# A change to a kernel

A Trainium2 kernel in raw Bass. Each change is traced through the code before it is run; then its result is given, and at the end why.

## The inputs

From the reference program:

~~~python
D_MODEL = 1024
BATCH = 1
SEQ = 512
DEPTH = 2
DEC_BATCH = 1
DEC_SEQ = 32
PAST_LEN = 256
CHUNK = 64
N_A_LAYERS = DEPTH // 2
N_B_LAYERS = DEPTH - N_A_LAYERS
CONV_CH = D_MODEL
CONV_WIDTH = 31
N_HEADS = 16
QK_NOPE = 64
QK_ROPE = 32
V_HEAD = 64
KV_LORA = 256
Q_LORA = 512
ROPE_THETA = 10000.0
QBLOCK = 128
NORM_EPS = 1e-6
ATTN_SCALE = 1.0 / math.sqrt(QK_NOPE + QK_ROPE)
kernel_name = 'yoco_conformer_conv_mla_stream_step'
_drawn_inputs = setup_inputs
def setup_inputs(seed: int = 0) -> dict:
    key = jax.random.key(seed)
    ks = jax.random.split(key, 24)
    f32 = jnp.float32
    nrm = lambda k, shape, fan: jax.random.normal(k, shape, f32) * (fan ** -0.5)
    gain = lambda k, shape: 1.0 + 0.05 * jax.random.normal(k, shape, f32)
    small = lambda k, shape: 0.02 * jax.random.normal(k, shape, f32)
    return {
        'x_prompt': jax.random.normal(ks[0], (BATCH, SEQ, D_MODEL), f32),
        'x_sample': jax.random.normal(ks[1], (DEC_BATCH, DEC_SEQ, D_MODEL), f32),
        'state_conv': jax.random.normal(ks[2], (N_A_LAYERS, DEC_BATCH, CONV_WIDTH - 1, CONV_CH), f32),
        'cache_kv_latent': jax.random.normal(ks[3], (DEC_BATCH, PAST_LEN, KV_LORA), f32),
        'cache_k_rope': jax.random.normal(ks[4], (DEC_BATCH, PAST_LEN, QK_ROPE), f32),
        'g_pre': gain(ks[5], (DEPTH, D_MODEL)),
        'g_post': gain(ks[6], (DEPTH, D_MODEL)),
        'w_a_in': nrm(ks[7], (N_A_LAYERS, D_MODEL, 3 * CONV_CH), D_MODEL),
        'w_a_dw': nrm(ks[8], (N_A_LAYERS, CONV_WIDTH, CONV_CH), CONV_WIDTH),
        'b_a_dw': small(ks[9], (N_A_LAYERS, CONV_CH)),
        'g_a_ln': gain(ks[10], (N_A_LAYERS, CONV_CH)),
        'b_a_ln': small(ks[11], (N_A_LAYERS, CONV_CH)),
        'w_a_out': nrm(ks[12], (N_A_LAYERS, CONV_CH, D_MODEL), CONV_CH),
        'g_kv_in': gain(ks[13], (D_MODEL,)),
        'w_kv_a': nrm(ks[14], (D_MODEL, KV_LORA + QK_ROPE), D_MODEL),
        'g_kv_a': gain(ks[15], (KV_LORA,)),
        'w_kv_b': nrm(ks[16], (KV_LORA, N_HEADS * (QK_NOPE + V_HEAD)), KV_LORA),
        'w_b_in': nrm(ks[17], (N_B_LAYERS, D_MODEL, Q_LORA + N_HEADS * V_HEAD), D_MODEL),
        'g_q_a': gain(ks[18], (N_B_LAYERS, Q_LORA)),
        'w_q_b': nrm(ks[19], (N_B_LAYERS, Q_LORA, N_HEADS * (QK_NOPE + QK_ROPE)), Q_LORA),
        'w_b_out': nrm(ks[20], (N_B_LAYERS, N_HEADS * V_HEAD, D_MODEL), N_HEADS * V_HEAD),
    }
def setup_inputs(seed=0):
    import zlib
    import numpy as np
    out = dict(_drawn_inputs(seed))
    spreads = {}
    factors = {}
    for name, (base, spread) in spreads.items():
        noise = np.random.default_rng([zlib.crc32(name.encode()), seed]).standard_normal(out[name].shape)
        drawn = base * np.exp(spread * noise) if base else spread * noise
        out[name] = __import__('jax').numpy.asarray(drawn.astype(out[name].dtype))
    for name, factor in factors.items():
        out[name] = (out[name] * factor).astype(out[name].dtype)
    return out
~~~

## The kernel

This version passes the check below. Parts that the changes do not touch are left out, as marked.

~~~python
from contextlib import ExitStack
import concourse.bass as bass
from concourse import mybir
F32 = mybir.dt.float32
F32R = mybir.dt.float32r
BF16 = mybir.dt.bfloat16
ALU = mybir.AluOpType
ACT = mybir.ActivationFunctionType
AX_X = mybir.AxisListType.X
P = 128
D = 1024
KD = D // P
SEQ, DEC, PAST = 512, 32, 256
T = SEQ + DEC
HB = T // 2
NB = 2
LORA = 256
KL = LORA // P
QL = 512
KQ = QL // P
HEADS, NOPE, ROPE, VH = 16, 64, 32, 64
# ... lines 22 to 25 left out
WIDTH = 31
HIST = WIDTH - 1
VCOLS = HIST + SEQ + HIST + DEC
CCOLS = VCOLS - HIST
CHUNK = 64
EPS = 1e-6
SCALE = 1.0 / float(NOPE + ROPE) ** 0.5
NEG = -1e30
MROWS = SEQ // P
QK = NOPE + ROPE + MROWS
STAGES = 5
# ... lines 37 to 43 stand in the diff
GLU_AHEAD = (0, 3, 6, 6, 6, 6, 15)
YMEAN, YSQ = (7, 4), (0, 1)
def folds(j):
    return 2 * j
U_IN = 0
U_AO = U_IN + 8 * KD
U_KV = U_AO + 2 * KD
U_Q = U_KV + KD
# ... lines 52 to 54 left out
U_BO = U_G + NG * GU
UNITS = U_BO + 2 * KD
FINAL_DVE, FINAL_POOL = ((0, 1, 2, 3), (4, 5, 6, 7, 3)), ((4, 5, 6, 7), (0, 1, 2))
Y_ORDER = ((0, 4, 1, 5, 2, 3, 6, 7), (4, 0, 5, 6, 1, 7, 3, 2))
F_EVACS = 12
# ... lines 60 to 66 stand in the diff
ZTASK = TASKS3.index(("z", 0, 0))
# ... lines 68 to 74 stand in the diff
    eng = {"rope": "dve", "nope": "act", "k": ("act", "dve")[half], "v": ("dve", "act")[m % 2]}[kind]
    return kind, m, half, eng
GTASKS = [group_task(*t) for t in (
    ("rope", 2, 0), ("rope", 2, 1), ("nope", 0, 0), ("k", 0, 0), ("v", 0), ("nope", 0, 1), ("v", 1), ("nope", 1, 0),
    ("nope", 1, 1), ("v", 2), ("k", 0, 1), ("v", 3), ("k", 1, 0), ("v", 4), ("k", 1, 1), ("v", 5), ("v", 6))]
# ... lines 80 to 122 left out
V_DW = 32
V_BDW = V_DW + 8 * WIDTH
# ... lines 125 to 128 left out
def unit_cols(u):
    if u < U_AO:
        return 384
    if U_KV <= u < U_Q:
# ... lines 133 to 136 left out
def unit_gain(u):
    if U_KV <= u < U_Q:
        return V_KVIN + (u - U_KV)
# ... lines 140 to 142 left out
def build(nc, x_t, state_t, ckv_t, ckr_t, w_in, w_ao, w_kv, w_bi, w_qb, w_kb, w_bo, vecs_d, cc_d, ss_d, krs_d,
          y_out, conv_out, c_out, kr_out):
    ctx = ExitStack()
    with ctx:
        def sem(name):
            return ctx.enter_context(nc.semaphore(name))
        def keep(name, shape, dt=F32, side="left"):
            return ctx.enter_context(nc.sbuf_tensor(name, shape, dt, side=side))
        def region(side, *specs):
            st = ExitStack()
            return st, [st.enter_context(nc.sbuf_tensor(n, s, d, side=side)) for n, s, d in specs]
        xT = keep("xT", [P, KD, T])
        zs = keep("zs", [P, KD, T])
# ... lines 156 to 159 left out
        ss = keep("ss", [P, T])
# ... lines 161 to 164 left out
        mean_b = keep("mean_b", [P, T])
        rstd_b = keep("rstd_b", [P, T])
        var_b = keep("var_b", [P, T])
# ... lines 168 to 171 left out
        sq = keep("sq", [P, 4, HB], F32, "right")
        left, (act_hi, act_lo, rtop_hi, rtop_lo) = region(
            "left", ("act_hi", [P, KD, T], F32R), ("act_lo", [P, KD, T], F32R),
            ("rtop_hi", [P, 8, 512], F32R), ("rtop_lo", [P, 8, 512], F32R))
        right, (y, v, sig, prod, part, ysums, state) = region(
            "right", ("y", [P, KD, T], F32), ("v", [P, 2, VCOLS], F32), ("sig", [P, T], F32),
# ... lines 178 to 183 stand in the diff
        c_lo = keep("c_lo", [P, KL, KEYS], F32R, "right")
        right, (qa, cf, kr_ps) = region("right", ("qa", [P, KQ, T], F32), ("cf", [P, KL, KEYS], F32),
                                        ("kr_ps", [2 * ROPE, HB], F32))
        right.close()
        left.close()
        left, (kT, probs, qT, vt, ident) = region(
# ... lines 190 to 192 left out
        right, (pT, rope_a, rope_r) = region(
            "right", ("pT", [P, 2, 512], F32), ("rope_a", [P, 2, HB], F32), ("rope_r", [P, 2, T], F32))
        right.close()
        left.close()
        right, (fsq,) = region("right", ("fsq", [P, NB, 6, HB], F32))
        right.close()
        left, (o_hi, btop_hi, o_lo, btop_lo) = region(
            "left", ("o_hi", [P, KD, T], F32R), ("btop_hi", [P, 8, 512], F32R),
# ... lines 201 to 207 stand in the diff
        acc = [flat[:, 4 * 512 + CCOLS * i:4 * 512 + CCOLS * i + CCOLS] for i in range(2)]
        x_in = [sem(f"x_in{i}") for i in range(4)]
        vecs_in, tables_in, state_in = sem("vecs_in"), sem("tables_in"), sem("state_in")
        cache_in, c_stored = sem("cache_in"), sem("c_stored")
        stage_in = [sem(f"stage_in{i}") for i in range(STAGES)]
        conv_out_done, rope_moved, krows_in, outs_done = (
            sem("conv_out_done"), sem("rope_moved"), sem("krows_in"), sem("outs_done"))
        hi_done = sem("hi_done")
        xsq_done, uhi_done = sem("xsq_done"), sem("uhi_done")
        sqrt_done = sem("sqrt_done")
        sig_done, z_evac, prod_done, ysq_done, gate_done = (
            sem("sig_done"), sem("z_evac"), sem("prod_done"), sem("ysq_done"), sem("gate_done"))
        state_put, fold_done = sem("state_put"), sem("fold_done")
        diag_done = sem("diag_done")
        ln_silu, yz_hi, msq_done = sem("ln_silu"), sem("yz_hi"), sem("msq_done")
        o_evac, osq_done, hsq_done, xn_hi = sem("o_evac"), sem("osq_done"), sem("hsq_done"), sem("xn_hi")
        p_evac, psq_done, c_hi_done, qn_hi_done = sem("p_evac"), sem("psq_done"), sem("c_hi_done"), sem("qn_hi_done")
        g_evac_act, exp_done, pt_evac_act = sem("g_evac_act"), sem("exp_done"), sem("pt_evac_act")
        oe_hi, oe_lo = sem("oe_hi"), sem("oe_lo")
        oo_hi, f_evac, fsq_done = sem("oo_hi"), sem("f_evac"), sem("fsq_done")
        const_set, dve_self, var_done, rstd_done = sem("const_set"), sem("dve_self"), sem("var_done"), sem("rstd_done")
        scaled = sem("scaled")
        u_full, u_lo = sem("u_full"), sem("u_lo")
        tap_done, y_ready = sem("tap_done"), sem("y_ready")
        ln_norm, yz_full = sem("ln_norm"), sem("yz_full")
        h_done, xn_full, xn_lo_dve = sem("h_done"), sem("xn_full"), sem("xn_lo_dve")
        xsum_done, xsum1_done = sem("xsum_done"), sem("xsum1_done")
        osum_done, hsum_done, qsum_done, fsum_done = sem("osum_done"), sem("hsum_done"), sem("qsum_done"), sem("fsum_done")
        kr_done, c_full, qn_full = sem("kr_done"), sem("c_full"), sem("qn_full")
        g_evac_dve, rope_done, max_done, prob_done, pt_evac_dve, att_done = (
            sem("g_evac_dve"), sem("rope_done"), sem("max_done"), sem("prob_done"), sem("pt_evac_dve"), sem("att_done"))
        oo_lo, y_done = sem("oo_lo"), sem("y_done")
        pool_self, y_done_pool = sem("pool_self"), sem("y_done_pool")
        mask_set = sem("mask_set")
        pool_set, lo_done, v_done, padd_done = sem("pool_set"), sem("lo_done"), sem("v_done"), sem("padd_done")
        yz_lo, xn_lo, c_lo_done, qn_lo_done = sem("yz_lo"), sem("xn_lo"), sem("c_lo_done"), sem("qn_lo_done")
        xstat_done, mt_done, ystat_done, ymean_done, o_done, ostat_done, hstat_done = (
            sem("xstat_done"), sem("mt_done"), sem("ystat_done"), sem("ymean_done"), sem("o_done"), sem("ostat_done"), sem("hstat_done"))
        ptap_done = sem("ptap_done")
        p_done, pstat_done, g_done = sem("p_done"), sem("pstat_done"), sem("g_done")
        scores_done, pt_done, pv_done, f_done, fstat_done = (
            sem("scores_done"), sem("pt_done"), sem("pv_done"), sem("f_done"), sem("fstat_done"))
        def blk(b):
            return slice(b * HB, (b + 1) * HB)
        def pair(b0):
            return ps[:, b0:b0 + 2, 0:HB]
        def joined(q):
            return flat[:, 1024 * q + 512 - HB:1024 * q + 512 + HB]
        def half_of(q, b):
            return ps[:, 2 * q + b, 512 - HB:512] if b == 0 else ps[:, 2 * q + b, 0:HB]
        def silu_out(n):
            b, k = divmod(n, KD)
            return ps[:, SILU_BANKS[b][k % 2], 0:HB]
        def two(ap):
            return ap.rearrange("p (b t) -> p b t", b=NB)
        def slot(u):
            n = unit_cols(u)
            if u >= U_G:
                m = u - U_G
# ... lines 267 to 278 stand in the diff
            elif u < U_Q:
                act.wait_ge(o_done, 12)
            elif u < U_Z:
                act.wait_ge(o_done, 16)
# ... lines 283 to 293 left out
        def unit_src(u):
            n = unit_cols(u)
            for first, src in ((U_BO, w_bo), (U_Q, None), (U_KV, w_kv), (U_AO, w_ao), (U_IN, w_in)):
                if u >= first:
                    break
            if src is not None:
                return src[u - first]
# ... lines 301 to 309 left out
        def hi(act, u):
            act.wait_ge(stage_in[u % STAGES], 16 * (u // STAGES + 1))
            wait_slot(act, u)
            if unit_gain(u) is not None:
                act.wait_ge(scaled, u - U_KV + 1)
            nc.scalar.activation(slot(u)[0], stage[:, u % STAGES, 0:unit_cols(u)], ACT.Copy).then_inc(hi_done, 1)
        def lo(pool, u):
            pool.wait_ge(hi_done, u + 1)
            h, l = slot(u)
# ... lines 319 to 322 left out
        def mm3(out, w, xh, xl, start, stop):
            wh, wl = w
            nc.tensor.matmul(out, wh, xh, start=start, stop=False)
            nc.tensor.matmul(out, wh, xl, start=False, stop=False)
            return nc.tensor.matmul(out, wl, xh, start=False, stop=stop)
        def cols(w, c, n=P):
            return w[0][:, c:c + n], w[1][:, c:c + n]
        block = ctx.enter_context(nc.Block())
        @block.sync
        def _(sp):
# ... lines 333 to 346 left out
            for j in range(KD):
# ... lines 348 to 351 left out
                sp.dma_start(conv_out[:, j, HIST:2 * HIST], v[:, j % 2, VCOLS - HIST:VCOLS]).then_inc(conv_out_done, 16)
            for u in range(U_AO + KD, U_KV):
                load(u)
            sp.wait_ge(ptap_done, 1)
            sp.dma_start(cc[:], cc_d).then_inc(tables_in, 16)
            sp.dma_start(ss[:], ss_d).then_inc(tables_in, 16)
            sp.dma_start(kr[ROPE:2 * ROPE, 0:T], krs_d).then_inc(tables_in, 16)
            sp.dma_start(kr[2 * ROPE:3 * ROPE, T:KEYS], ckr_t).then_inc(cache_in, 16)
            for u in range(U_KV, U_KV + 4):
# ... lines 361 to 363 left out
            for u in range(U_KV + 4, U_G + GU):
# ... lines 365 to 368 left out
            sp.dma_start(kr_out, kr[2 * ROPE:3 * ROPE, 0:T]).then_inc(outs_done, 16)
# ... lines 370 to 373 left out
            for h in range(2 * GH):
                sp.dma_start(kT[2 * ROPE:QK, h, :], kr[2 * ROPE:QK, :]).then_inc(krows_in, 16)
                sp.dma_start(qT[3 * ROPE:QK, h, :], kr[0:MROWS, 0:T]).then_inc(krows_in, 16)
# ... lines 377 to 399 left out
        def _(act):
# ... lines 401 to 404 left out
            def xsquare(n):
                b, i = divmod(n, KD // 2)
                act.wait_ge(x_in[n // 2], 16)
                nc.scalar.activation(y[:, 2 * i:2 * i + 2, blk(b)], xT[:, 2 * i:2 * i + 2, blk(b)], ACT.Square).then_inc(xsq_done, 1)
            def sqrt_of(n, b=None):
                s = slice(0, T) if b is None else blk(b)
                act.wait_ge(var_done, n + 1)
                nc.scalar.activation(var_b[:, s], var_b[:, s], ACT.Sqrt).then_inc(sqrt_done, 1)
# ... lines 413 to 423 left out
            for n in range(2 * KD):
                b, k = divmod(n, KD)
                act.wait_ge(u_full, n + 1)
                nc.scalar.activation(act_hi[:, k, blk(b)], ps[:, 6 + n % 2, 0:HB], ACT.Copy).then_inc(uhi_done, 1)
# ... lines 428 to 434 left out
            def ysquare(j):
# ... lines 436 to 438 left out
                nc.scalar.activation(sq[:, 2 * (j % 2):2 * (j % 2) + 2, :], two(y[:, j, :]), ACT.Square).then_inc(ysq_done, 1)
            def tap_product(j, i):
                w, after = tap_split(j)[1] + i, i + PRODS
                act.wait_ge(v_done, j + 1)
                if i >= PRODS:
                    act.wait_ge(padd_done, PADDS * j + max(1, i - PRODS))
                elif j:
                    act.wait_ge(padd_done, PADDS * (j - 1) + (after if after < POOL_TAPS else max(1, i)))
                nc.scalar.activation(prod[:, i % PRODS, :], v[:, j % 2, w:w + CCOLS], ACT.Copy,
                                     scale=vecs[:, V_DW + WIDTH * j + w:V_DW + WIDTH * j + w + 1]).then_inc(prod_done, 1)
            def evac_z(j):
                act.wait_ge(mt_done, 3 * j + 3)
                nc.scalar.activation(zs[:, j, :], joined((3 * j + 2) % 2), ACT.Copy).then_inc(z_evac, 1)
            def gate_silu(j):
                nc.scalar.activation(zs[:, j, :], zs[:, j, :], ACT.Silu).then_inc(gate_done, 1)
            act.wait_ge(state_in, 16)
            for j in range(KD + 1):
                nxt, c = 8 * (j + 1), j - 1
                taps = WIDTH - tap_split(c)[1] if c >= 0 else 0
# ... lines 458 to 461 left out
                def units(*which):
# ... lines 463 to 466 left out
                if j in (1, 2):
                    products(*range(2, POOL_TAPS))
                    taps = 0
                    evac_z(c)
                if j < KD:
                    if j >= 2:
                        act.wait_ge(y_ready, j - 1)
                    nc.scalar.activation(v[:, j % 2, HIST + SEQ:2 * HIST + SEQ], state[:, j, :], ACT.Copy).then_inc(state_put, 1)
                units(0, 1)
                products(2)
                units(2)
                products(3)
                units(3)
                if j < KD:
                    act.wait_ge(mt_done, 3 * j + 1)
# ... lines 482 to 486 left out
                units(4)
                products(4)
                units(5)
                products(5)
                units(6)
                products(6)
                units(7)
# ... lines 494 to 498 left out
                if j == KD - 3:
                    act.wait_ge(pool_set, 2)
                    for i in range(PE_TAPS):
                        col = V_DW + WIDTH * (KD - 1) + LAST_DVE_TAPS + i
                        nc.scalar.activation(diags[i], eye, ACT.Copy, scale=vecs[:, col:col + 1]).then_inc(diag_done, 1)
                if 1 < j < KD - 1:
                    evac_z(j)
            for i in range(4):
                hi(act, U_AO + i)
            load_table(ACT.Sqrt)
            for i in range(4, KD - 1):
                hi(act, U_AO + i)
            act.wait_ge(fold_done, folds(KD - 3))
            act.wait_ge(y_ready, KD)
            for b in range(NB):
                nc.scalar.activation(sq[:, 2 + b, :], y[:, KD - 1, blk(b)], ACT.Square).then_inc(ysq_done, 1)
            def mean_square(b):
                act.wait_ge(ymean_done, b + 1)
# ... lines 517 to 529 stand in the diff
                nc.scalar.activation(act_hi[:, k, blk(b)], y[:, k, blk(b)], ACT.Copy).then_inc(yz_hi, 1)
            for b in range(NB):
                act.wait_ge(var_done, N_LN + b + 1)
                nc.scalar.activation(var_b[:, blk(b)], ps[:, YSQ[b], 0:HB], ACT.Sqrt).then_inc(sqrt_done, 1)
                if b == 0:
                    for i in range(AO_EARLY - 1):
                        hi(act, U_AO + KD + i)
            load_table(ACT.Silu)
            hi(act, U_AO + KD + AO_EARLY - 1)
# ... lines 539 to 550 stand in the diff
                if n in AO_AFTER:
                    hi(act, U_AO + KD + AO_EARLY + AO_AFTER.index(n))
                if n >= 12:
                    evac_o(n - 12)
            split_yz(2 * KD - 1)
            def hsquare(n):
                b, m = divmod(n, KD)
                act.wait_ge(h_done, n + 1)
                nc.scalar.activation(y[:, m, blk(b)], xT[:, m, blk(b)], ACT.Square).then_inc(hsq_done, 1)
            def xn_split(n):
                b, m = divmod(n, KD)
                act.wait_ge(xn_full, n + 1)
# ... lines 563 to 569 stand in the diff
                elif kind == "q":
                    nc.scalar.activation(y[:, KL + m, blk(b)], src, ACT.Square).then_inc(psq_done, 1)
                    nc.scalar.activation(qa[:, m, blk(b)], src, ACT.Copy).then_inc(p_evac, 1)
                elif m < KL:
                    nc.scalar.activation(y[:, m, blk(b)], src, ACT.Square).then_inc(psq_done, 1)
                    nc.scalar.activation(cf[:, m, blk(b)], src, ACT.Copy).then_inc(p_evac, 1)
# ... lines 576 to 582 stand in the diff
            sqrt_of(N_O[0], 0)
            for n, tiles in ((8, ()), (9, (0, 1, 2)), (10, (3, 4, 5, 6)), (11, (7,))):
                evac_o(n)
                for i in tiles:
                    hsquare(i)
            for u in range(U_KV, U_KV + 5):
# ... lines 589 to 591 left out
            for u in range(U_KV + 5, U_KV + 7):
# ... lines 593 to 596 left out
            hi(act, U_KV + 7)
# ... lines 598 to 623 left out
            for k in range(KL):
                nc.scalar.activation(c_hi[:, k, T:KEYS], cf[:, k, T:KEYS], ACT.Copy).then_inc(c_hi_done, 1)
# ... lines 626 to 633 left out
            for p in range(ZTASK, len(TASKS3)):
# ... lines 635 to 641 left out
                if C_AT <= i < C_AT + KL:
                    k = i - C_AT
                    act.wait_ge(c_full, k + 1)
                    nc.scalar.activation(c_hi[:, k, 0:T], cf[:, k, 0:T], ACT.Copy).then_inc(c_hi_done, 1)
                if Q_AT <= i < Q_AT + KQ:
                    k = i - Q_AT
                    act.wait_ge(qn_full, k + 1)
                    nc.scalar.activation(qn_hi[:, k, :], qa[:, k, :], ACT.Copy).then_inc(qn_hi_done, 1)
            def gevac(n):
# ... lines 651 to 657 left out
                if kind == "nope":
                    for e in range(2):
                        last = nc.scalar.activation(qT[0:NOPE, slot0 + e, blk(half)], ps[64 * e:64 * e + 64, bank, 0:HB], ACT.Copy)
                elif kind == "k":
                    for e in range(2):
                        last = nc.scalar.activation(kT[0:NOPE, slot0 + e, 400 * half:400 * half + 400],
                                                    ps[64 * e:64 * e + 64, bank, 0:400], ACT.Copy)
                else:
                    rows = min(P, KEYS - P * m)
                    last = nc.scalar.activation(vt[0:rows, KT * (g % 2) + m, :], ps[0:rows, bank, 0:GH * VH], ACT.Copy)
# ... lines 668 to 683 left out
            def pt_evac(i):
# ... lines 685 to 687 left out
                nc.scalar.activation(pT[:, 0, 0:n], ps[:, 4, 0:n], ACT.Copy).then_inc(pt_evac_act, 1)
            for i in range(STEPS):
# ... lines 690 to 699 left out
                for k in O_EARLY_AT.get(i, ()):
                    nc.scalar.activation(o_hi[:, k, blk(0)], zs[:, k, blk(0)], ACT.Copy).then_inc(oe_hi, 1)
                for u in AHEAD.get(i, ()):
                    hi(act, U_G + u)
            def oo_split(n):
                b, k = O_LATE[n]
                nc.scalar.activation(o_hi[:, k, blk(b)], zs[:, k, blk(b)], ACT.Copy).then_inc(oo_hi, 1)
            def evac_f(n):
# ... lines 708 to 711 left out
                nc.scalar.activation(fsq[:, b, m if m < 6 else m - 4, :], ps[:, f_bank(n), 0:HB], ACT.Square).then_inc(fsq_done, 1)
                if n < F_EVACS:
                    nc.scalar.activation(zs[:, m, blk(b)], ps[:, f_bank(n), 0:HB], ACT.Copy,
# ... lines 715 to 726 left out
        def _(dve):
# ... lines 728 to 739 left out
            def variance(n, src, count, b=None):
                s = slice(0, T) if b is None else blk(b)
                dst = var_b[:, s] if b is not None else two(var_b[:])
                nc.vector.tensor_scalar(dst, src, 1.0 / count, EPS, ALU.mult, ALU.add).then_inc(var_done, 1)
            def stat(n):
                bank = {N_IN: 4, N_IN + 1: 5, N_LN: LN_RSTD, N_LN + 1: LN_RSTD, N_O[0]: 4, N_O[1]: 5,
                        N_H[0]: 4, N_H[1]: 5}[n]
                return ps[:, bank, 0:HB]
            def inverse(n, dst=None, b=None):
                s = slice(0, T) if b is None else blk(b)
                dve.wait_ge(sqrt_done, n + 1)
                nc.vector.reciprocal(dst[:, s] if dst is not None else stat(n), var_b[:, s]).then_inc(rstd_done, 1)
# ... lines 752 to 758 left out
            def u_split(n):
                b, k = divmod(n, KD)
                dve.wait_ge(uhi_done, n + 1)
                nc.vector.tensor_tensor(act_lo[:, k, blk(b)], ps[:, 6 + n % 2, 0:HB], act_hi[:, k, blk(b)].bitcast(F32),
# ... lines 763 to 779 left out
            def glu(j):
                a = joined((3 * j + 1) % 2)
                dve.wait_ge(sig_done, j + 1)
                dve.wait_ge(mt_done, 3 * j + 2)
# ... lines 784 to 787 left out
                nc.vector.tensor_tensor(v[:, j % 2, 2 * HIST + SEQ:VCOLS], a[:, SEQ:T], sig[:, SEQ:T],
# ... lines 789 to 794 left out
            for j in range(KD):
                last = j == KD - 1
                taps = tap_split(j)[0]
# ... lines 798 to 801 left out
                for w in range(taps):
# ... lines 803 to 805 left out
                    src = v[:, j % 2, w:w + CCOLS]
                    tap = vecs[:, V_DW + WIDTH * j + w:V_DW + WIDTH * j + w + 1]
                    if w == 0:
                        ins = nc.vector.tensor_scalar(dst, src, tap, vecs[:, V_BDW + j:V_BDW + j + 1], ALU.mult, ALU.add)
                    elif w == 1:
                        ins = nc.vector.tensor_scalar(dst, src, tap, None, ALU.mult)
                    else:
                        dve.wait_ge(tap_done, taps_issued - 1)
                        ins = nc.vector.scalar_tensor_tensor(out=dst, in0=src, scalar=tap, in1=dst,
# ... lines 815 to 820 left out
                dve.wait_ge(padd_done, PADDS * j + WIDTH - tap_split(j)[1] - 1)
# ... lines 822 to 827 left out
                if last:
# ... lines 829 to 831 left out
                    dve.wait_ge(ptap_done, 1)
# ... lines 833 to 847 left out
            def gate(n):
# ... lines 849 to 851 left out
                nc.vector.tensor_tensor(y[:, k, blk(b)], silu_out(n), zs[:, k, blk(b)], ALU.mult).then_inc(yz_full, 1)
            moments(0)
            moments(1)
            inverse(N_LN, None, 0)
            centred = centre(0)
            for n in range(2 * KD):
                b, k = divmod(n, KD)
                following = centre(n + 1) if n + 1 < 2 * KD else 0
                if n == KD:
                    dve.wait_ge(ln_norm, KD)
                    inverse(N_LN + 1, None, 1)
                dve.wait_ge(dve_self, centred)
                nc.vector.tensor_tensor(y[:, k, blk(b)], y[:, k, blk(b)], stat(N_LN + b), ALU.mult).then_inc(ln_norm, 1)
# ... lines 865 to 868 left out
            def residual(b, gain, evacuated, count, done, between=None):
                def scale(m):
# ... lines 871 to 873 left out
                    return link(nc.vector.scalar_tensor_tensor(
                        out=ps[:, RES_BANKS[b][m % 3], 0:HB], in0=zs[:, m, blk(b)], scalar=vecs[:, gain + m:gain + m + 1],
# ... lines 876 to 884 left out
            def rotate_keys(b):
                dve.wait_ge(p_evac, TASKS3.index(("kv", 2, b)) + 1)
                if b == 0:
                    dve.wait_ge(tables_in, 48)
                dst = kr[2 * ROPE:3 * ROPE, blk(b)]
                tmp = var_b[2 * ROPE:3 * ROPE, blk(b)]
                nc.vector.tensor_tensor(dst, kr_ps[0:ROPE, :], cc[0:ROPE, blk(b)], ALU.mult)
                n = link(nc.vector.tensor_tensor(tmp, kr_ps[ROPE:2 * ROPE, :], kr[ROPE:2 * ROPE, blk(b)], ALU.mult))
                dve.wait_ge(dve_self, n)
                nc.vector.tensor_tensor(dst, dst, tmp, ALU.add).then_inc(kr_done, 1)
            def ofold(b, i):
                fold(y[:, 0:2, blk(b)], y[:, 2 * i:2 * i + 2, blk(b)], osq_done, KD * b + 2 * i + 2, osum_done,
# ... lines 897 to 900 left out
            def xn_rest_dve(n):
                b, m = divmod(n, KD)
                dve.wait_ge(xn_hi, n + 1)
                nc.vector.tensor_tensor(act_lo[:, m, blk(b)], zs[:, m, blk(b)], act_hi[:, m, blk(b)].bitcast(F32),
# ... lines 905 to 909 left out
            for b in range(NB):
# ... lines 911 to 931 left out
                for m in range(KD):
                    nc.vector.tensor_tensor(zs[:, m, blk(b)], stat(N_H[b]), xT[:, m, blk(b)], ALU.mult).then_inc(xn_full, 1)
# ... lines 934 to 961 left out
            variance(N_KV, pair(4), LORA)
# ... lines 963 to 977 left out
            def gevac(n):
# ... lines 979 to 984 left out
                if kind == "rope":
                    src = ps[:, bank, 0:HB]
# ... lines 987 to 990 left out
                    nc.vector.tensor_tensor(rope_a[:, 0, :], src, cc[:, blk(half)], ALU.mult)
                    nc.vector.tensor_tensor(rope_a[0:64, 1, :], src[64:128], ss[64:128, blk(half)], ALU.mult)
                    at = link(nc.vector.tensor_tensor(rope_a[64:128, 1, :], src[0:64], ss[0:64, blk(half)], ALU.mult))
# ... lines 994 to 1040 left out
            def gated(i):
                g, s = item(i)
                dve.wait_ge(pv_done, i + 1)
                if s < 8:
                    m, q = 2 * g + s // 4, P * (s % 4)
                    nc.vector.tensor_tensor(zs[:, m, q:q + P], ps[:, out_bank(i), 0:P], zs[:, m, q:q + P], ALU.mult).then_inc(att_done, 1)
                else:
                    dst = zs[:, 2 * g:2 * g + 2, SEQ:T]
# ... lines 1049 to 1053 left out
            dve.wait_ge(p_evac, len(TASKS3))
# ... lines 1055 to 1068 left out
            for n, (b, k) in enumerate(O_LATE):
                dve.wait_ge(oo_hi, n + 1)
                nc.vector.tensor_tensor(o_lo[:, k, blk(b)], zs[:, k, blk(b)], o_hi[:, k, blk(b)].bitcast(F32),
# ... lines 1072 to 1074 left out
            for b in range(NB):
# ... lines 1076 to 1080 left out
                def scale(i, b=b, tiles=tiles):
# ... lines 1082 to 1092 left out
                    return out, link(nc.vector.tensor_tensor(out, zs[:, m, blk(b)], rstd, ALU.mult))
# ... lines 1094 to 1101 left out
        def _(pool):
# ... lines 1103 to 1120 left out
            def tap_add(j, i):
# ... lines 1122 to 1125 left out
                if i >= 2:
                    pool.wait_ge(padd_done, PADDS * j + i - 1)
                nc.gpsimd.tensor_tensor(p, prod[:, i % PRODS, :], prod[:, 0, :] if i == 1 else p,
                                        ALU.add).then_inc(padd_done, 1)
# ... lines 1130 to 1143 left out
            for j in range(KD + 1):
                nxt, c = 8 * (j + 1), j - 1
                adds = WIDTH - tap_split(c)[1] if c >= 0 else 0
                def units(*which):
# ... lines 1148 to 1157 left out
                units(0)
                add(1)
                units(1)
                add(2)
                units(2)
                add(3)
                units(3, 4)
# ... lines 1165 to 1167 left out
                units(5)
# ... lines 1169 to 1171 left out
                units(6)
                add(6)
                units(7)
# ... lines 1175 to 1177 left out
            for u in range(U_AO, U_AO + KD):
# ... lines 1179 to 1182 left out
            for i in range(AO_EARLY):
                lo(pool, U_AO + KD + i)
            for n in range(2 * KD):
                b, k = divmod(n, KD)
                rest(y[:, k, blk(b)], act_hi[:, k, blk(b)], act_lo[:, k, blk(b)], n + 1, yz_lo, yz_hi)
                if n + 1 in AO_AFTER:
                    lo(pool, U_AO + KD + AO_EARLY + AO_AFTER.index(n + 1))
            def xn_rest(n):
                b, m = divmod(n, KD)
                rest(zs[:, m, blk(b)], act_hi[:, m, blk(b)], act_lo[:, m, blk(b)], n + 1, xn_lo, xn_hi)
            for u in range(U_KV, U_KV + 7):
# ... lines 1194 to 1196 left out
            for u in range(U_KV + 7, U_Z):
# ... lines 1198 to 1202 left out
            def mask_rows(rows, cols, value, first):
                area = kr[rows:rows + MROWS, 0:cols]
# ... lines 1205 to 1207 left out
                nc.gpsimd.affine_select(out=area, in_=area, compare_op=ALU.is_ge, fill=0.0, base=-first,
                                        pattern=[[1, cols]], channel_multiplier=-P).then_inc(mask_set, 1)
                pool.wait_ge(mask_set, steps + 2)
                nc.gpsimd.affine_select(out=area, in_=area, compare_op=ALU.is_ge, fill=0.0, base=first + CHUNK - 1,
                                        pattern=[[-1, cols]], channel_multiplier=P).then_inc(mask_set, 1)
                pool.wait_ge(mask_set, steps + 3)
            pool.wait_ge(ptap_done, 1)
            mask_rows(0, T, 1.0, 0)
            mask_rows(3 * ROPE, KEYS, NEG, CHUNK)
# ... lines 1217 to 1235 left out
            for u in range(U_G + KD, UNITS):
                for k in O_EARLY_AT.get({U_BO + 4: 30, U_BO + 5: 31}.get(u), ()):
                    rest(zs[:, k, blk(0)], o_hi[:, k, blk(0)], o_lo[:, k, blk(0)], k + 1, oe_lo, oe_hi)
                lo(pool, u)
            for b in range(NB):
# ... lines 1241 to 1244 left out
                for i, m in enumerate(tiles):
                    nc.gpsimd.tensor_tensor(zs[:, m, blk(b)], zs[:, m, blk(b)], rstd_b[:, blk(b)],
                                            ALU.mult).then_inc(pool_self, 1)
                    if i:
                        before = tiles[i - 1]
                        pool.wait_ge(pool_self, base + i)
                        nc.gpsimd.tensor_tensor(xT[:, before, blk(b)], xT[:, before, blk(b)], zs[:, before, blk(b)],
                                                ALU.add).then_inc(y_done_pool, 1)
                pool.wait_ge(pool_self, base + len(tiles))
                nc.gpsimd.tensor_tensor(xT[:, tiles[-1], blk(b)], xT[:, tiles[-1], blk(b)], zs[:, tiles[-1], blk(b)],
                                        ALU.add).then_inc(y_done_pool, 1)
        @block.tensor
        def _(pe):
            def sums(bank, src, k, done=None):
                ins = nc.tensor.matmul(ps[:, bank, 0:HB], ones[:], src, start=k == 0, stop=k == KD - 1)
# ... lines 1260 to 1266 left out
            def last_taps():
                pe.wait_ge(v_done, KD)
                pe.wait_ge(state_put, KD)
                pe.wait_ge(diag_done, PE_TAPS)
                for i in range(PE_TAPS):
                    w = LAST_DVE_TAPS + i
                    first, last = i == 0, i == PE_TAPS - 1
                    nc.tensor.matmul(ps[:, 0, 0:SEQ], diags[i], v[:, (KD - 1) % 2, w:w + SEQ], start=first, stop=last)
# ... lines 1275 to 1280 stand in the diff
                        for k in range(KD):
                            if b == 0:
                                ready(pe, k)
                                if k == 2:
                                    xstat(1)
                            pe.wait_ge(u_lo, KD * b + k + 1)
                            for t in range(2):
                                last = mm3(half_of(t, b), cols(slot(k), P * t), act_hi[:, k, blk(b)],
                                           act_lo[:, k, blk(b)], k == 0, k == KD - 1)
                                if b and k == KD - 1:
# ... lines 1291 to 1304 stand in the diff
                        w = cols(slot(8 * j + k), P * i)
                        for b in range(NB):
                            last = mm3(half_of(t % 2, b), w, act_hi[:, k, blk(b)], act_lo[:, k, blk(b)],
                                       k == 0, k == KD - 1)
                    last.then_inc(mt_done, 1)
            def ysum(out, src, first):
                return nc.tensor.matmul(out, ones[:], src, start=first, stop=not first)
# ... lines 1312 to 1314 left out
            for b in range(NB):
                mean, squares = ps[:, YMEAN[b], 0:HB], ps[:, YSQ[b], 0:HB]
                if b:
                    ysum(mean, ysums[:, 0, blk(b)], True)
                ysum(mean, y[:, KD - 1, blk(b)], False).then_inc(ymean_done, 1)
# ... lines 1320 to 1325 stand in the diff
                        ready(pe, units + k)
                    if fresh is not None:
                        fresh(k)
                    last = mm3(ps[:, bank, 0:HB], cols(slot(units + k), P * m), act_hi[:, k, blk(b)],
                               act_lo[:, k, blk(b)], k == 0, k == KD - 1)
                    if stats is not None and k == KD // 2 - 1:
                        stats()
                return last
            def square_sums(bank, src, tiles=2):
                for i in range(tiles):
                    last = nc.tensor.matmul(ps[:, bank, 0:HB], ones[:], src[:, i, :], start=i == 0, stop=i == tiles - 1)
                return last
            def ostat(b):
                pe.wait_ge(osum_done, 3 * (b + 1))
                square_sums(4 + b, y[:, 0:2, blk(b)]).then_inc(ostat_done, 1)
# ... lines 1341 to 1351 stand in the diff
                b, m = divmod(n, KD)
                if n >= 4:
# ... lines 1354 to 1360 stand in the diff
                for b in range(NB):
                    last = square_sums(4 + b, y[:, 0:KL, blk(b)], KL)
                last.then_inc(pstat_done, 1)
            def qstat():
                pe.wait_ge(qsum_done, 2)
                for b in range(NB):
                    last = square_sums(6 + b, y[:, KL:KL + 2, blk(b)])
                last.then_inc(pstat_done, 1)
            for p, (kind, m, b) in enumerate(TASKS3):
                if p >= 4:
                    pe.wait_ge(p_evac, p - 3)
                else:
                    pe.wait_ge(o_evac, 13 + p)
# ... lines 1374 to 1387 stand in the diff
                    pe.wait_ge(g_evac_act, evacs("act", n - 1))
                    pe.wait_ge(g_evac_dve, evacs("dve", n - 1))
            def gtask(n):
                g, i = divmod(n, NTASK)
                kind, m, half, _ = GTASKS[i]
# ... lines 1393 to 1406 left out
                if kind in ("rope", "nope"):
                    for k in range(KQ):
                        last = mm3(ps[:, bank, 0:HB], cols(slot(base + k), P * m), qn_hi[:, k, blk(half)],
                                   qn_lo[:, k, blk(half)], k == 0, k == KQ - 1)
                elif kind == "k":
                    keys = slice(400 * half, 400 * half + 400)
                    for k in range(KL):
                        last = mm3(ps[:, bank, 0:400], cols(slot(base + KQ + k), P * m), c_hi[:, k, keys],
                                   c_lo[:, k, keys], k == 0, k == KL - 1)
                else:
                    rows = min(P, KEYS - P * m)
                    keys = slice(P * m, P * m + rows)
                    for k in range(KL):
                        wh, wl = cols(slot(base + KQ + k), GH * NOPE, GH * VH)
# ... lines 1421 to 1427 left out
            def scores(i):
# ... lines 1429 to 1431 left out
                if i == 0:
                    pe.wait_ge(p_evac, len(TASKS3))
# ... lines 1434 to 1446 left out
                else:
                    for e in range(GH):
                        h = GH * (g % 2) + e
                        last = nc.tensor.matmul(ps[DEC * e:DEC * e + DEC, 2 * (i % 2), 0:SKEYS],
                                                qT[0:NOPE + ROPE, h, SEQ:T], kT[0:NOPE + ROPE, h, SEQ:KEYS],
# ... lines 1452 to 1471 left out
            def values(i):
# ... lines 1473 to 1478 left out
                if s < 8:
                    for t in range(s % 4 + 1):
                        for e in range(2):
                            col = VH * (2 * (s // 4) + e)
                            last = nc.tensor.matmul(ps[64 * e:64 * e + 64, out_bank(i), 0:P], vt[:, v0 + t, col:col + VH],
# ... lines 1484 to 1495 left out
            def fproduct(n, kts):
                m, b = FTASKS[n]
                for k in kts:
                    if n in FSTAT_SLOTS and k == KD // 2:
                        fstat1(FSTAT_SLOTS[n])
                    last = mm3(ps[:, f_bank(n), 0:HB], cols(slot(U_BO + 8 * (m // 4) + k), P * (m % 4)), o_hi[:, k, blk(b)],
                               o_lo[:, k, blk(b)], k == 0, k == KD - 1)
                return last
            def early(k):
# ... lines 1505 to 1511 left out
            for i in range(STEPS):
# ... lines 1513 to 1519 left out
                if F_EARLY_AT <= i < F_EARLY_AT + O_EARLY:
                    early(i - F_EARLY_AT)
# ... lines 1522 to 1560 left out
def kernel(x_prompt, x_sample, state_conv, cache_kv_latent, cache_k_rope,
# ... lines 1562 to 1581 left out
    half = ROPE // 2
    wkv = np.concatenate([wkv, wkv[..., LORA + half:], wkv[..., LORA:LORA + half]], axis=-1)
    wqb = tiles(w_q_b[0]).reshape(KQ, P, NG, GH, NOPE + ROPE)
    nope = wqb[..., :NOPE].reshape(KQ, P, NG, GH * NOPE)
    rope = wqb[..., NOPE:].reshape(KQ, P, NG, GH, 2, half).transpose(0, 1, 2, 4, 3, 5).reshape(KQ, P, NG, GH * ROPE)
    wqb = np.concatenate([nope, rope], axis=-1).transpose(2, 0, 1, 3).reshape(NG * KQ, P, 3 * P)
    wkb = tiles(w_kv_b).reshape(KL, P, NG, GH, 2, NOPE).transpose(2, 0, 1, 4, 3, 5).reshape(NG * KL, P, 2 * GH * NOPE)
    vec = np.concatenate(
        [columns(g_pre[0]), columns(g_pre[1]), columns(g_post[0]), columns(g_post[1]),
         f(w_a_dw)[0].T.reshape(KD, P, WIDTH).transpose(1, 0, 2).reshape(P, KD * WIDTH),
# ... lines 1592 to 1598 left out
    ss = np.concatenate([np.tile(sin, (4, 1)), -np.tile(sin, (4, 1))], axis=0)
    krs = np.concatenate([-sin, sin], axis=0)
    arrays = {
# ... lines 1602 to 1604 left out
        "vecs_d": vec, "cc_d": cc, "ss_d": ss, "krs_d": krs,
    }
    arrays = {k: np.ascontiguousarray(a) for k, a in arrays.items()}
    outs = {"y_out": (P, KD, T), "conv_out": (P, KD, 2 * HIST), "c_out": (P, KL, T), "kr_out": (ROPE, T)}
# ... lines 1609 to 1619 left out
~~~

## The check

Each version is built for the chip and then run in the instruction-level simulator with its race detector on. The run must end, and the outputs must be finite and agree with the reference within bounds. A version can fail by a data race, a semaphore race, a deadlock, NaN or inf, wrong values, a read of memory that it has not written, or a refusal by the build. The simulator fills memory that was never written with NaN and refuses most reads of bytes that still belong to an earlier tile.

## Change 1, to the kernel above

~~~diff
--- before.py
+++ after.py
@@ -37,7 +37,7 @@
 RING = 16
 POOL_TAPS = 7
 PADDS = POOL_TAPS - 1
-LAST_DVE_TAPS, PE_TAPS = 10, 13
+LAST_DVE_TAPS, PE_TAPS = 5, 18
 def tap_split(j):
     return (LAST_DVE_TAPS, LAST_DVE_TAPS + PE_TAPS) if j == KD - 1 else (WIDTH - POOL_TAPS, WIDTH - POOL_TAPS)
 PRODS = 4
@@ -60,7 +60,8 @@
 FSTAT_SLOTS = {13: (0, 1, 4), 14: (5,), 15: (2,)}
 AO_EARLY = 3
 AO_AFTER = (4, 6, 8, 9, 10)
-LATE_SILUS = {2: KD - 2, 3: KD - 1}
+EARLY_SLOTS = range(U_AO + KD, U_AO + KD + AO_EARLY)
+LATE_SILUS = {3: KD - 2, 4: KD - 1}
 TASKS3 = ([("kv", m, 0) for m in range(3)] + [("q", m, 0) for m in range(KQ)]
           + [("kv", m, 1) for m in range(3)] + [("q", m, 1) for m in range(KQ)]
           + [("z", m, b) for m in range(KD) for b in range(2)])
@@ -68,7 +69,8 @@
 C_AT, Q_AT = 4, 6
 RES_BANKS = ((6, 7, 5), (6, 7, 4))
 LN_RSTD = 5
-SILU_BANKS = ((6, 3), (6, 7))
+SILU_BANKS = ((6, 1), (6, 7))
+O_BANKS = (0, 2, 3, 1)
 O_FIRST = 3
 N_IN, N_LN, N_O, N_H, N_KV, N_Q, N_F = 0, 2, (4, 6), (5, 7), 8, 9, 10
 def group_task(kind, m, half=0):
@@ -178,6 +180,9 @@
             ("prod", [P, PRODS, CCOLS], F32), ("part", [P, 2, CCOLS], F32),
             ("ysums", [P, 2, T], F32), ("state", [P, KD, HIST], F32))
         right.close()
+        right, (_, early) = region("right", ("below_early", [P, KD * T + 2 * VCOLS], F32),
+                                   ("early", [P, 2 * AO_EARLY, 512], F32R))
+        right.close()
         qn_hi = keep("qn_hi", [P, KQ, T], F32R, "right")
         qn_lo = keep("qn_lo", [P, KQ, T], F32R, "right")
         c_hi = keep("c_hi", [P, KL, KEYS], F32R, "right")
@@ -201,7 +206,8 @@
             ("o_lo", [P, KD, T], F32R), ("btop_lo", [P, 8, 512], F32R))
         left.close()
         diags = [cc[:, P * i:P * i + P] for i in range(4)] + [kr[:, P * i:P * i + P] for i in range(6)] + [
-            ss[:, P * i:P * i + P] for i in range(3)]
+            ss[:, P * i:P * i + P] for i in range(3)] + [mean_b[:, P * i:P * i + P] for i in range(1, 4)] + [
+            var_b[:, P * i:P * i + P] for i in range(4)]
         eye = mean_b[:, 0:P]
         ps = ctx.enter_context(nc.psum_tensor("ps", [P, 8, 512], F32))
         flat = ps[:].rearrange("p b n -> p (b n)")
@@ -267,12 +273,17 @@
                 if m < NG * GU + KD:
                     return rlow_hi[:, m % 8, 0:n], rlow_lo[:, m % 8, 0:n]
                 return btop_hi[:, m % 8, 0:n], btop_lo[:, m % 8, 0:n]
+            if u in EARLY_SLOTS:
+                return early[:, u - U_AO - KD, 0:n], early[:, AO_EARLY + u - U_AO - KD, 0:n]
             s = u % RING
             if s < 8:
                 return rlow_hi[:, s, 0:n], rlow_lo[:, s, 0:n]
             return rtop_hi[:, s - 8, 0:n], rtop_lo[:, s - 8, 0:n]
         def wait_slot(act, u):
             if u < RING:
+                return
+            if u in EARLY_SLOTS:
+                act.wait_ge(padd_done, PADDS * (KD - 1) + WIDTH - tap_split(KD - 1)[1] - 1)
                 return
             if u < U_KV:
                 act.wait_ge(mt_done, 3 * (u // 8 - 1))
@@ -517,13 +528,12 @@
                 nc.scalar.activation(rstd_b[:, blk(b)], ps[:, YMEAN[b], 0:HB], ACT.Square, scale=1.0 / D).then_inc(msq_done, 1)
             mean_square(0)
             hi(act, U_AO + KD - 1)
-            evac_z(KD - 1)
             mean_square(1)
             def evac_o(n):
                 b, m = divmod(n, KD)
                 act.wait_ge(o_done, n + 1)
-                nc.scalar.activation(y[:, m, blk(b)], ps[:, n % 4, 0:HB], ACT.Square).then_inc(osq_done, 1)
-                nc.scalar.activation(zs[:, m, blk(b)], ps[:, n % 4, 0:HB], ACT.Copy).then_inc(o_evac, 1)
+                nc.scalar.activation(y[:, m, blk(b)], ps[:, O_BANKS[n % 4], 0:HB], ACT.Square).then_inc(osq_done, 1)
+                nc.scalar.activation(zs[:, m, blk(b)], ps[:, O_BANKS[n % 4], 0:HB], ACT.Copy).then_inc(o_evac, 1)
             def split_yz(n):
                 b, k = divmod(n, KD)
                 act.wait_ge(yz_full, n + 1)
@@ -539,12 +549,16 @@
             for n in range(2 * KD):
                 b, k = divmod(n, KD)
                 act.wait_ge(ln_norm, n + 1)
+                if n == 1:
+                    act.wait_ge(sqrt_done, N_LN + 2)
                 if n >= 2:
                     act.wait_ge(yz_full, n - 1)
                 nc.scalar.activation(silu_out(n), y[:, k, blk(b)], ACT.Silu, bias=vecs[:, V_BLN + k:V_BLN + k + 1],
                                      scale=vecs[:, V_GLN + k:V_GLN + k + 1]).then_inc(ln_silu, 1)
                 if n >= 1:
                     split_yz(n - 1)
+                if n == 2:
+                    evac_z(KD - 1)
                 if n in LATE_SILUS:
                     act.wait_ge(z_evac, KD)
                     gate_silu(LATE_SILUS[n])
@@ -563,7 +577,7 @@
                 nc.scalar.activation(act_hi[:, m, blk(b)], zs[:, m, blk(b)], ACT.Copy).then_inc(xn_hi, 1)
             def evac_p(p):
                 kind, m, b = TASKS3[p]
-                src = ps[:, p % 4, 0:HB]
+                src = ps[:, O_BANKS[p % 4], 0:HB]
                 act.wait_ge(p_done, p + 1)
                 if kind == "z":
                     nc.scalar.activation(zs[:, m, blk(b)], src, ACT.Silu).then_inc(p_evac, 1)
@@ -576,7 +590,7 @@
                 else:
                     if b:
                         act.wait_ge(kr_done, 1)
-                    nc.scalar.activation(kr_ps[:], ps[0:2 * ROPE, p % 4, 0:HB], ACT.Copy).then_inc(p_evac, 1)
+                    nc.scalar.activation(kr_ps[:], ps[0:2 * ROPE, O_BANKS[p % 4], 0:HB], ACT.Copy).then_inc(p_evac, 1)
             load_table(ACT.Sqrt)
             for n in range(4, 8):
                 evac_o(n)
@@ -1275,6 +1289,13 @@
                     ins = nc.tensor.matmul(ps[:, 1, 0:DEC], diags[i], v[:, (KD - 1) % 2, w + SEQ + HIST:w + CCOLS],
                                            start=first, stop=last)
                 ins.then_inc(ptap_done, 1)
+            def gate_input(j):
+                for k in range(KD):
+                    w = cols(slot(8 * j + k), 2 * P)
+                    for b in range(NB):
+                        last = mm3(half_of((3 * j + 2) % 2, b), w, act_hi[:, k, blk(b)], act_lo[:, k, blk(b)],
+                                   k == 0, k == KD - 1)
+                last.then_inc(mt_done, 1)
             for j in range(KD):
                 if j == 0:
                     for b in range(NB):
@@ -1291,14 +1312,17 @@
                                     last.then_inc(mt_done, 1)
                 for i in range(2 if j == 0 else 0, 3):
                     t = 3 * j + i
-                    if t == 3 * KD - 1:
-                        last_taps()
                     if i == 0:
                         pe.wait_ge(v_done, j)
                     elif i == 1:
                         pe.wait_ge(z_evac, j)
                     else:
                         pe.wait_ge(sig_done, j + 1)
+                        if j == KD - 1:
+                            last_taps()
+                        else:
+                            gate_input(j)
+                        continue
                     for k in range(KD):
                         if i == 0:
                             ready(pe, 8 * j + k)
@@ -1320,6 +1344,7 @@
                 ysum(squares, ysums[:, 1, blk(b)], True)
                 pe.wait_ge(ysq_done, KD + b)
                 ysum(squares, sq[:, 2 + b, :], False).then_inc(ystat_done, 1)
+            gate_input(KD - 1)
             def product(bank, units, m, b, kts, stats=None, fresh=None):
                 for k in kts:
                     if m == 0 and b == 0:
@@ -1341,11 +1366,12 @@
             def hstat(b):
                 pe.wait_ge(hsum_done, 3 * (b + 1))
                 square_sums(6 + b, y[:, 0:2, blk(b)]).then_inc(hstat_done, 1)
-            pe.wait_ge(z_evac, KD)
             for k in range(KD):
                 pe.wait_ge(yz_lo, k + 1)
                 for m in range(O_FIRST):
-                    last = product(m, U_AO, m, 0, [k])
+                    if k == 0 and m == 1:
+                        pe.wait_ge(z_evac, KD)
+                    last = product(O_BANKS[m], U_AO, m, 0, [k])
                     if k == KD - 1:
                         last.then_inc(o_done, 1)
             for n in range(O_FIRST, 2 * KD):
@@ -1354,7 +1380,7 @@
                     pe.wait_ge(o_evac, n - 3)
                 if n == KD:
                     pe.wait_ge(yz_lo, 2 * KD)
-                product(n % 4, U_AO + 8 * (m // 4), m % 4, b, range(KD),
+                product(O_BANKS[n % 4], U_AO + 8 * (m // 4), m % 4, b, range(KD),
                         {KD: lambda: ostat(0), KD + 4: lambda: hstat(0)}.get(n)).then_inc(o_done, 1)
             def cstat():
                 pe.wait_ge(psq_done, 2 * KL + KQ)
@@ -1374,14 +1400,14 @@
                 units, col = {"kv": (U_KV, m), "q": (U_Q, m), "z": (U_Z + 8 * (m // 4), m % 4)}[kind]
                 if kind == "kv" and m == KL:
                     for k in range(KD):
-                        last = mm3(ps[0:2 * ROPE, p % 4, 0:HB], cols(slot(U_KV + k), LORA, 2 * ROPE),
+                        last = mm3(ps[0:2 * ROPE, O_BANKS[p % 4], 0:HB], cols(slot(U_KV + k), LORA, 2 * ROPE),
                                    act_hi[:, k, blk(b)], act_lo[:, k, blk(b)], k == 0, k == KD - 1)
                     last.then_inc(p_done, 1)
                     continue
                 def xn_ready(k, b=b):
                     pe.wait_ge(xn_lo_dve if k % 2 else xn_lo, KD // 2 * b + k // 2 + 1)
                 stats = {0: lambda: ostat(1), 4: lambda: hstat(1), 10: lambda: cstat(), ZTASK: lambda: qstat()}.get(p)
-                product(p % 4, units, col, b, range(KD), stats,
+                product(O_BANKS[p % 4], units, col, b, range(KD), stats,
                         xn_ready if (kind, m) == ("kv", 0) else None).then_inc(p_done, 1)
             def wait_evacs(n):
                 if n:
~~~

### Trace

1. The diff, in order.
 - `LAST_DVE_TAPS, PE_TAPS` go from 10, 13 to 5, 18.
 - `EARLY_SLOTS` names units U_AO+8 to U_AO+10; `LATE_SILUS` becomes {3: 6, 4: 7}.
 - `SILU_BANKS[0]` becomes (6, 1); `O_BANKS = (0, 2, 3, 1)` is new.
 - A tensor `early` [P, 6, 512] is laid above `below_early` on the right side.
 - `diags` gains 3 blocks in `mean_b` and 4 in `var_b`.
 - `slot` and `wait_slot` get a branch for the early units.
 - `evac_z(KD - 1)` leaves its place before `mean_square(1)` and goes into the silu loop at n == 2.
 - `evac_o`, `evac_p` and the PE products use `O_BANKS`; the silu loop gains a wait on `sqrt_done`.
 - PE gets `gate_input(j)`. `last_taps()` now follows `sig_done`, and `gate_input(KD - 1)` runs after the `ysum` loop. The wait on `z_evac` moves inside the k loop.

2. Taps. For j = 7, `tap_split` gives (5, 23); before it gave (10, 23). DVE does taps 0 to 4, PE 5 to 22, ACT and Pool 23 to 30. The second number is unchanged, so all `padd_done` arithmetic holds. The `diags` list has 4+6+3+3+4 = 20 entries and 18 are used: indices 13 to 15 are `mean_b` columns 128 to 511, 16 and 17 are `var_b` columns 0 to 255. Both tensors are 544 wide, and `eye` sits in `mean_b` columns 0 to 127, untouched.

3. Could a diag be overwritten before PE reads it? It is written at ACT's j == 5. ACT's next printed write of `var_b` is the Sqrt after `var_done` N_LN+1, whose inputs come from the PE `ysum` behind `last_taps`. The moments code is partly left out, but its inputs are `ymean_done` and `ystat_done`, both later on PE. The Trainium skill (TensorE page) states that matmuls start and complete in program order, so those increments cover the tap reads.

4. `early` bytes. In floats, y is 8*544 = 4352 and v is 2*604 = 1208, so `early` spans 5560 to 8632. It overlays `sig` (544), `prod` (4*574 = 2296) and a piece of `part`. The first early `hi` follows ACT's `act.wait_ge(y_ready, KD)`, which stands behind DVE's last y tile, and waits `padd_done` 6*7+31-23-1 = 49, the full count of 42+7 Pool adds. Thus Pool's `prod` reads are finished, and `sig` and `part` have been consumed by the last DVE tile.

5. Later owners of those bytes. `c_hi` spans 4352 to 5952, `c_lo` to 7552, `qa` to 9728. PE reads early slots for output tiles 4 to 7, n up to 15. `evac_p` writes `qa` after `p_done`, later on PE than those products. The printed `c_hi` fills stand after the first projections. This closes on PE order.

6. PSUM. `gate_input(7)` uses `half_of(23 % 2 = 1, b)`: banks 2 and 3. Silu of half 0 now uses banks 6 and 1, clear of them. Bank 1 is also `YSQ[1]`; the Sqrt of b = 1 reads it, and at n == 1 ACT waits `sqrt_done` N_LN+2 before writing it. The first early output tile goes to bank 0 (`YSQ[0]`, long read); tiles 1 and 2 use banks 2 and 3, and `pe.wait_ge(z_evac, KD)` stands at k == 0, m == 1. Tile n = 3 uses bank 1 after `yz_lo` 8, hence after gates 1, 3, 5 and 7 have read it.

7. Is bank reuse in front of `last_taps` sound? Tile t = 22 uses banks 0 and 1 and is read by the GLU; `last_taps` waits `v_done` 8 and writes banks 0 and 1. Tile t = 21 used banks 2 and 3 and is read by the sigmoid; `sig_done` 8 is waited before `gate_input(7)`. Closed.

8. Semaphore counts. `gate_input` increments `mt_done` to 3j+3, the last to 24. ACT's units U_AO..U_AO+7 (64 to 71) wait 3*(8-1) = 21, reached at j = 6, so they do not need the deferred product. Units 75 to 79 wait 24 and are first touched at n = 4. `evac_z(7)` at n == 2 waits 24 and PE needs nothing from n ≥ 2 first, so no cycle appears.

9. Deferring the product also extends the life of its operands. `gate_input(7)` reads `act_hi[:, k, blk(b)]` and `act_lo[:, k, blk(b)]` for every k, as `u`. Who overwrites them? `split_yz(n)` does: `act_hi[:, k, blk(b)], y[:, k, blk(b)], ACT.Copy`. Before the change `evac_z(KD - 1)`, with its wait `mt_done` 24, stood ahead of every `split_yz`. That wait was the guard, and it moved with the block.

10. The new ACT order by hand. At n = 0: wait `ln_norm` 1, Silu 0. At n = 1: wait `ln_norm` 2, `sqrt_done` 4, Silu 1, then `split_yz(0)`, which waits only `yz_full` 1 and writes `act_hi[:, 0, blk(0)]`. At n = 2: Silu 2, `split_yz(1)` writes `act_hi[:, 1, blk(0)]`, and only then `evac_z(7)` waits `mt_done` 24.

11. Can another chain imply that PE finished? `yz_full` 1 comes from DVE `gate(0)`. Its wait lines are left out, but it cannot need the late silus, because `gate_silu(6)` and `gate_silu(7)` come at n = 3 and 4, after ACT itself has waited `yz_full` 2. `ln_norm` and `sqrt_done` trace back to `ystat_done`. On PE `ystat_done` of b = 1 is posted by the `ysum` just in front of `gate_input(KD - 1)`, so it says nothing of the matmuls after it. Early `hi` waits `padd_done`; `hi` of U_AO+7 waits 21. None carries 24.

12. Hence the ACT writes of `act_hi` tiles 0 and 1 are unordered with PE's reads in `gate_input(7)`. Likewise Pool's `rest` writes `act_lo[:, 0, blk(0)]` after `yz_hi` 1. In time PE probably has passed k = 0 by then, since two square roots, a table load and the normalisation lie between; the values may well be right. That is timing only, and the skill's architecture page says engines are ordered only through semaphores.

13. Ranking. The `early` overlay, the diag blocks and the bank swaps close. The write of `act_hi` against the deferred gate product is open on every schedule, and the race detector is expected to report it before any value is compared.

Verdict before the run: it fails with a data race (chance of passing: 11 in 100).

### Result

The version failed with a data race.

~~~text
RaceCondition: Single-core race (core 0)
WRITE(act_hi) without proper synchronization with prior op READ(act_hi) which is PE instruction #1153, but this WRITE is only synchronized with PE instructions through #1150.
Prior Instruction I-5530 :  PE Matmult out=[dt.float32@ps_set+1264:[[4096, 128], [1, 272]]] in=[dt.float32r@act_hi_set:[[4352, 128], [1, 272]], dt.float32r@rtop_lo_set+256:[[4096, 128], [1, 128]]] start_tensor_calc=False stop_tensor_calc=False tile_size=(128, 128) tile_position=(0, 0) 
Current Instruction I-1030 : ACT Activation wait:S[yz_full]>=1 out=[dt.float32r@act_hi_set:[[4352, 128], [1, 272]]] in=[dt.float32@y_set:[[4352, 128], [1, 272]], 0, 1, 0] func=ActivationFunctionType.Copy  update:S[yz_hi]++1
~~~

## Trying a fix

Steps 9 to 12 found this fault. The write after `yz_full` 1 is `split_yz(0)`; PE #1153, into `ps` column 1264 (bank 2), is the third matmul of `gate_input(KD - 1)` at k = 0, b = 0. Synchronization reaches only #1150, short of `mt_done` 24.

~~~diff
--- before.py
+++ after.py
@@ -556,4 +556,6 @@
                 nc.scalar.activation(silu_out(n), y[:, k, blk(b)], ACT.Silu, bias=vecs[:, V_BLN + k:V_BLN + k + 1],
                                      scale=vecs[:, V_GLN + k:V_GLN + k + 1]).then_inc(ln_silu, 1)
+                if n == 1:
+                    act.wait_ge(mt_done, 3 * KD)
                 if n >= 1:
                     split_yz(n - 1)
~~~

`mt_done` 24 covers every matmul of the deferred product before ACT first writes `act_hi`; Pool's `act_lo` writes follow through `yz_hi`. PE needs no `yz_hi`, `yz_lo` or `z_evac` 8 to finish that product, so no cycle should arise. `evac_z(KD - 1)` and the early slots stay where the change put them. The remaining risk is a second fault hidden behind this race, in left-out bank or table code that the new `O_BANKS` order touches. Chance of passing: 82 in 100.

The patched version passed the check.

The run confirms that the added wait closes the race in the simulator and that no second fault hid behind it; it was not run on a chip. The patch cures the fault and adds slightly more order than needed: tile 0 needs only the reads at k = 0, yet ACT waits for the whole product. That gives up an overlap of `split_yz(0)`, `split_yz(1)` and Silu 2 with the later matmuls. The rest of the change stays.

## Why change 1 failed

A tile may be overwritten only when the write is ordered, by one wait or by a chain of waits, after its last read on the other engine. Before the change two waits for `mt_done` 24 stood ahead of every `split_yz`: the one in `evac_z(KD - 1)`, and the one in `wait_slot` for `hi` of units 72 to 74, where the new branch waits only `padd_done`. ACT's wait for `ymean_done` in `mean_square` covered the reads as well, because on PE the product then stood in front of the `ysum` that posts it; deferring the product past the `ysum` loop removed that cover.

A chip is exposed too: by the Trainium skill's architecture page engines are ordered only through semaphores. Whether values would be wrong there is not run.

The trace in hindsight. The forecast was right, by the real cause. Steps 9 to 11 decided it: the removed guard, the ACT order, and the exclusion of other chains. The message names tile 0; tile 1 is likely exposed too, since `split_yz(1)` also precedes `evac_z(7)`. Step 9 is wrong to call the wait in `evac_z` the only guard, because `hi` of units 72 to 74 waited for the same count, and `ymean_done`, posted later on PE than the product, covered its reads too. Step 11 rested partly on the left-out wait lines of `gate(n)`, step 12 on the left-out body of `rest` and on a timing guess. Pool's write of `act_lo`, which step 12 adds, is not named by the message; if `rest` waits `yz_hi`, as its arguments suggest, the patched version orders it too, because `yz_hi` now follows `mt_done` 24. The pass of the patched version, which leaves the `early` overlay, diag blocks and bank swaps alone, supports steps 2 to 7 in the simulator only.

To carry over. When a product is deferred past other work, list every later writer of its operands, and check that each is still ordered after the product: a completion wait moved with its consumer may now sit behind one of those writers, and an increment that the product used to precede no longer covers it.
